# A change to a kernel

A Trainium2 kernel in Tile. Each change is traced through the code before it is run; then its result is given, and at the end why.

## The inputs

From the reference program:

~~~python
D_MODEL = 2048
BATCH = 1
SEQ = 256
DEPTH = 1
ATTN_WIDTH = D_MODEL // 2
HEAD_DIM_ATTN = 128
N_HEADS_ATTN = ATTN_WIDTH // HEAD_DIM_ATTN
DILATION_PATTERNS = ((128, 1), (512, 4), (2048, 16))
RET_WIDTH = D_MODEL // 2
N_HEADS_RET = 4
RET_V_DIM = RET_WIDTH // N_HEADS_RET
RET_QK_DIM = RET_V_DIM // 2
RET_CHUNK = 128
MIX_WIDTH = ATTN_WIDTH + RET_WIDTH
IN_SPLIT_SIZES = (ATTN_WIDTH, ATTN_WIDTH, ATTN_WIDTH, ATTN_WIDTH,
                  N_HEADS_RET * RET_QK_DIM, N_HEADS_RET * RET_QK_DIM, RET_WIDTH, RET_WIDTH)
IN_PROJ_WIDTH = sum(IN_SPLIT_SIZES)
IN_SPLIT_IDX = tuple(int(i) for i in np.cumsum(IN_SPLIT_SIZES)[:-1])
NORM_EPS = 1e-6
MASK_VALUE = -1e30
DEPTH_2 = 2
N_A = DEPTH_2 // 2
N_B = DEPTH_2 - N_A
A_QK_DIM = 128
A_V_DIM = 2 * A_QK_DIM
A_HEADS = D_MODEL // A_V_DIM
A_WIDTH = A_HEADS * A_V_DIM
B_HEAD_DIM = 128
B_HEADS = D_MODEL // B_HEAD_DIM
B_WIDTH = B_HEADS * B_HEAD_DIM
BLOCK = 128
NEG = -1e30
EPS = 1e-5
_drawn_inputs = setup_inputs
def setup_inputs(seed=0):
    out = dict(first_inputs(seed))
    for name, value in second_inputs(seed + 1).items():
        if name != "x":
            out[name + "_2"] = value
    return out
def setup_inputs(seed=0):
    import zlib
    import numpy as np
    out = dict(_drawn_inputs(seed))
    spreads = {}
    factors = {'norm_gain': 8.0,
     'b_ada': 3.62,
     'final_gain': 2.694,
     'b_mod_2': 5.839,
     'a_lam_k2_2': 8.0,
     'a_subln_g_2': 8.0,
     'kv_b_mod_2': 8.0}
    for name, (base, spread) in spreads.items():
        noise = np.random.default_rng([zlib.crc32(name.encode()), seed]).standard_normal(out[name].shape)
        drawn = base * np.exp(spread * noise) if base else spread * noise
        out[name] = __import__('jax').numpy.asarray(drawn.astype(out[name].dtype))
    for name, factor in factors.items():
        out[name] = (out[name] * factor).astype(out[name].dtype)
    return out
~~~

## The kernel

This version passes the check below. Parts that the changes do not touch are left out, as marked.

~~~python
import math
from contextlib import ExitStack
import concourse.bass as bass
import concourse.tile as tile
from concourse import mybir
from concourse.masks import make_identity
from concourse._compat import with_exitstack
F32 = mybir.dt.float32
F32R = mybir.dt.float32r
I32 = mybir.dt.int32
AF = mybir.ActivationFunctionType
ALU = mybir.AluOpType
AX = mybir.AxisListType
P = 128
S = 256
D = 2048
KT = 16
CW = 1024
NEG = -1e30
HUGE = 1e34
QS = 128.0 ** -0.5
ALPHA = 4.0 ** 0.25
LAM_INIT = 0.8 - 0.6 * math.exp(0.0)
RAW_BUFS = 7
# ... lines 25 to 48 stand in the diff
    nc = tc.nc
    PSUM = bass.MemoryType.PSUM
    cst = ctx.enter_context(tc.tile_pool(name="cst", bufs=1))
    stp = ctx.enter_context(tc.tile_pool(name="stp", bufs=SPLIT_BUFS))
    hyp = ctx.enter_context(tc.tile_pool(name="hyp", bufs=HY_BUFS))
    blkp = ctx.enter_context(tc.tile_pool(name="blkp", bufs=15))
    tmp = ctx.enter_context(tc.tile_pool(name="tmp", bufs=2))
    drp = ctx.enter_context(tc.tile_pool(name="drp", bufs=1, space=bass.MemoryType.DRAM))
    pacc = ctx.enter_context(tc.tile_pool(name="pacc", bufs=4, space=PSUM))
    psd = ctx.enter_context(tc.tile_pool(name="psd", bufs=4, space=PSUM))
    pfree = {"ps": 4, "s": 4, "pT": 2, "bias": 2, "hy": HY_BUFS, "blk": 15}
    users = {}
    cnt = [0]
    def uid(s):
        cnt[0] += 1
        return f"{s}{cnt[0]}"
    def ptile():
        return psd.tile([P, 512], F32, tag="ps", name=uid("ps"))
    def blk():
        assert pfree["blk"] > 0
        pfree["blk"] -= 1
        return blkp.tile([P, CW], F32, tag="blk", name=uid("blk"))
    def need_blk(n_):
        return ("wait", lambda: pfree["blk"] >= n_)
    def done(name, n_, total):
        users[name] = users.get(name, 0) + 1
        if users[name] == total:
            pfree["blk"] += n_
    def t_(shape, tag, bufs=2, dt=F32):
        return tmp.tile(shape, dt, tag=tag, name=uid(tag), bufs=bufs)
    def c_(shape, name, dt=F32):
        return cst.tile(shape, dt, tag=name, name=name)
    V, AC, PE, GP = nc.vector, nc.scalar, nc.tensor, nc.gpsimd
    def mm(o, l, r, start, stop):
        PE.matmul(o, l, r, start=start, stop=stop, skip_group_check=True)
    def rsqrt(y, v, n):
        t = t_([P, n], "rsq")
        yi = y.bitcast(I32)
        V.tensor_scalar(yi, v.bitcast(I32), 1, None, op0=ALU.logical_shift_right)
        V.tensor_scalar(yi, yi, -1, 0x5F3759DF, op0=ALU.mult, op1=ALU.add)
        for _ in range(3):
            V.scalar_tensor_tensor(t, y, -0.5, y, op0=ALU.mult, op1=ALU.mult)
            V.tensor_tensor(t, t, v, op=ALU.mult)
            V.scalar_tensor_tensor(y, t, 1.5, y, op0=ALU.add, op1=ALU.mult)
    class Sched:
        def __init__(self):
            self.act, self.queue, self.width, self.freed = [], [], WIDTH, 0
        def add(self, gen, front=False):
            if front:
                self.act.insert(0, [gen, None])
            else:
                self.queue.append(gen)
# ... lines 101 to 135 left out
                return ptile() if arg == "ps" else True
# ... lines 137 to 148 left out
        def until(self, cond):
            n = 0
            while not cond():
                self.tick()
                n += 1
                assert n < 400, "stuck"
    sched = Sched()
    ready = set()
    def when(*keys):
        return ("wait", lambda: all(k in ready for k in keys))
    ident = c_([P, P], "ident")
    make_identity(nc, ident)
    ones = c_([P, P], "ones")
# ... lines 162 to 165 left out
    vc, v1, v2, v3 = c_([P, 32], "vc"), c_([P, 80], "v1"), c_([P, P], "v2"), c_([P, P], "v3")
    cth, cact = c_([P, 32], "cth"), c_([P, 32], "cact")
# ... lines 168 to 179 left out
        AC.activation(cth, vc, AF.Tanh, scale=0.5)
        V.scalar_tensor_tensor(cact, cth, 1.0, vc, op0=ALU.add, op1=ALU.mult)
        V.tensor_scalar(cact, cact, 0.5, None, op0=ALU.mult)
# ... lines 183 to 199 left out
        for i, nm in enumerate(("a_lam_q1_2", "a_lam_k1_2", "a_lam_q2_2", "a_lam_k2_2")):
# ... lines 201 to 207 left out
        return stp.tile([P, CW], F32, tag="raw", name=uid("raw"), bufs=RAW_BUFS)
    xT = c_([P, KT, S], "xT")
    ss = c_([P, 4], "ss")
    rst = c_([P, 512], "rst")
# ... lines 212 to 218 left out
        AC.activation(t, t, AF.Square, accum_out=ss[:, 2 * ti + hf : 2 * ti + hf + 1])
# ... lines 220 to 227 left out
    def broadcast_cols(cols, dst):
        nn = len(cols)
        dg = t_([P, 512], "s", 4)
        for i, c in enumerate(cols):
            V.tensor_scalar(dg[:, i * P : (i + 1) * P], ident, c, None, op0=ALU.mult)
        pb = ptile()
        mm(pb[:, 0 : nn * P], ones, dg[:, 0 : nn * P], True, True)
        AC.copy(dst[:, 0 : nn * P], pb[:, 0 : nn * P])
# ... lines 236 to 238 left out
        for _ in range(4):
# ... lines 240 to 261 left out
        for _ in range(4):
# ... lines 263 to 305 left out
        p_, n_ = shape
# ... lines 307 to 311 left out
        V.tensor_scalar(u, e, 2.0, None, op0=ALU.add)
        V.reciprocal(u, u)
        V.tensor_tensor(u, u, e, op=ALU.mult)
        V.tensor_tensor(e, u, u, op=ALU.mult)
# ... lines 316 to 319 left out
        V.tensor_tensor(w, w, u, op=ALU.mult)
        V.tensor_scalar(u, x, 0.0, None, op0=ALU.min)
# ... lines 322 to 324 left out
    subc = c_([P, 2], "subc")
# ... lines 326 to 338 left out
        V.tensor_scalar(afg, fgain, ALPHA, None, op0=ALU.mult)
# ... lines 340 to 351 left out
        V.tensor_scalar(lam, lam, LAM_INIT, None, op0=ALU.add)
    A1, B1 = c_([P, KT], "A1"), c_([P, KT], "B1")
    A2, B2 = c_([P, KT], "A2"), c_([P, KT], "B2")
    A3, B3 = c_([P, KT], "A3"), c_([P, KT], "B3")
    A4, B4 = c_([P, KT], "A4"), c_([P, KT], "B4")
    g1c, g2c = c_([P, KT], "g1c"), c_([P, KT], "g2c")
# ... lines 358 to 382 left out
        for kt in range(4 * i, 4 * i + 4):
# ... lines 384 to 403 left out
    def mod_ss(w, ccol, A, B, bshift, bscale, gain, beta, key, i):
        v = w.rearrange("(k p) (g n) -> k p g n", p=P, n=D)
        def src(kt):
            return v[kt, :, 0:2, i * 512 : (i + 1) * 512]
        return Slice(src, ccol, lambda sl: shift_scale(sl, i, A, B, bshift, bscale, gain, beta, (key, i)))
    def mod_gate(w, ccol, i, done, row=None):
# ... lines 410 to 414 left out
    ss1 = [mod_ss(w_ada, 0, A1, B1, lambda: bada[:, 0:16], lambda: bada[:, 16:32], lambda: ngain, None, "h1", i)
           for i in range(4)]
    ss2 = [mod_ss(wm0, 16, A2, B2, lambda: v2[:, 0:16], lambda: v2[:, 16:32], lambda: fgain, None, "h2", i)
           for i in range(4)]
    ss3 = [mod_ss(wkv, 16, A3, B3, lambda: v2[:, 96:112], lambda: v2[:, 112:128], lambda: v3[:, 0:16],
                  lambda: v3[:, 16:32], "h3", i) for i in range(4)]
    ss4 = [mod_ss(wm1, 16, A4, B4, lambda: v2[:, 48:64], lambda: v2[:, 64:80], lambda: v3[:, 0:16],
                  lambda: v3[:, 16:32], "h4", i) for i in range(4)]
    gt1 = [mod_gate(w_ada, 0, i, lambda sl, i=i: gate_cols(sl, i, g1c, lambda: bada[:, 32:48], "g1")) for i in range(2)]
    gt2 = [mod_gate(wm0, 16, i, lambda sl, i=i: gate_cols(sl, i, g2c, lambda: v2[:, 32:48], "g2")) for i in range(2)]
    gt3 = [mod_gate(wm1, 16, i, lambda sl, i=i: gate_rows(sl, i),
                    a["b_mod_2"][1:2, 2 * D + i * CW : 2 * D + (i + 1) * CW]) for i in range(2)]
    H = {}
    def hy_tile():
# ... lines 429 to 460 stand in the diff
        def more():
            rest()
            AC.activation(x, x, AF.Identity, bias=ab0[:, kt : kt + 1], scale=ag0[:, kt : kt + 1])
            ready.add(("xa", kt))
        return more
    makers = {"h1": make_h1, "h2": make_h2, "h3": make_h3, "h4": make_h4}
    def need_h(key, kt):
        if (key, kt) not in H:
            if key[0] == "h":
                sched.until(lambda: (key, kt) in ready)
                makers[key](kt)()
            else:
                sched.until(lambda: (key, kt) in H)
# ... lines 474 to 502 stand in the diff
            o = r.banks[0][:, 0:S]
            mm(o, hi[:, w], h[:, 0, :], ck.first and j == 0, False)
            mm(o, hi[:, w], h[:, 1, :], False, False)
            mm(o, lo[:, w], h[:, 0, :], False, ck.last and j == 7)
# ... lines 507 to 559 stand in the diff
            AC.activation(s[:, cs], s[:, cs], AF.Exp, bias=mx[:, i : i + 1], accum_out=sm[:, i : i + 1])
    def biased(s, pscore, bias, groups, mx):
        for cs, i in groups:
            V.tensor_tensor_reduce(s[:, cs], pscore[:, cs], bias[:, cs], 1.0, -3.0e38, ALU.add, ALU.max,
                                   mx[:, i : i + 1])
    FULL = [(slice(0, 256), 0), (slice(256, 512), 1)]
    CAUS = [(slice(0, 256), 0), (slice(256, 384), 1)]
    def gate_feat(kt_key, o, z):
        y = t_([P, S], "w1", W1)
        V.scalar_tensor_tensor(y, o, 0.5, z, op0=ALU.mult, op1=ALU.mult)
        hy = hy_tile()
        AC.copy(hy[:, 0, :], y)
        V.tensor_tensor(hy[:, 1, :], y, hy[:, 0, :].bitcast(F32), op=ALU.subtract)
        H[kt_key] = hy
    def dilated_head(h):
        yield when("dl", "ka", "qa")
        cs = slice((h % 4) * S, (h % 4 + 1) * S)
        q, k = T["qa"][h // 4][:, cs], T["ka"][h // 4][:, cs]
        sc = yield ("get", "ps")
        for ti in range(2):
# ... lines 580 to 622 left out
    def dilated_gate(h):
        yield when("za", ("dil", h))
        yield ("wait", lambda: pfree["hy"] > 0)
        cs = slice((h % 4) * S, (h % 4 + 1) * S)
# ... lines 627 to 632 left out
        for ti, o in ((0, o0), (1, o1)):
# ... lines 634 to 638 left out
        V.tensor_scalar(dst, dst, 0.5, None, op0=ALU.mult)
# ... lines 640 to 643 left out
        cs = slice(h * S, (h + 1) * S)
        q, k = T["qkr"][0][:, cs], T["qkr"][1][:, cs]
        sc = yield ("get", "ps")
# ... lines 647 to 656 left out
        V.tensor_tensor(w, w, s, op=ALU.add)
        yield
        V.scalar_tensor_tensor(s, sc, QS, w, op0=ALU.mult, op1=ALU.mult)
# ... lines 660 to 664 left out
        for ti in range(2):
# ... lines 666 to 674 left out
    def tok_gate(o, rs, z, keys, col):
        yield ("get", "s")
        y = t_([P, 512], "s", 4)
        for ti in range(2):
# ... lines 679 to 689 left out
        yield ("wait", lambda: pfree["hy"] > 1)
        for b in range(2):
            hy = hy_tile()
            src = tr[:, b * S : (b + 1) * S]
# ... lines 694 to 701 left out
        yield ("free", "ps")
    def ret_gate(h):
        yield when("zr", ("ret", h))
        cs = slice(h * S, (h + 1) * S)
        yield from tok_gate([T["qkr"][0][:, cs], T["qkr"][1][:, cs]], rs_ret[:, 2 * h : 2 * h + 2],
                            [T["zr"][0][:, cs], T["zr"][1][:, cs]], [("y1", 8 + 2 * h), ("y1", 9 + 2 * h)], None)
# ... lines 708 to 835 stand in the diff
    def causal_transpose(tr, s):
        for i, c in enumerate((256, 0, 128)):
            PE.transpose(tr[:, i * P : (i + 1) * P], s[:, c : c + P], ident)
    def diff_head(h):
        r_ = h // 4
        yield when(f"dq{r_}", f"dk{r_}", "cz", "cols")
        hh = h % 4
# ... lines 843 to 858 left out
        for m in range(2):
            for cs, i in CAUS:
                AC.activation(s[m][:, cs], s[m][:, cs], AF.Exp, bias=mx[:, 2 * m + i : 2 * m + i + 1],
                              scale=slope, accum_out=sm[:, 2 * m + i : 2 * m + i + 1])
        V.reciprocal(sm, sm)
        V.tensor_scalar(sm[:, 2:4], sm[:, 2:4], lam, None, op0=ALU.mult)
        for cs, i in CAUS:
# ... lines 866 to 883 left out
        cs = slice(hh * S, (hh + 1) * S)
        mm(ov[:, 0:S], pT[:, 0:P], v[0][:, cs], True, True)
        mm(ov[:, S : 2 * S], pT[:, P : 2 * P], v[0][:, cs], True, False)
        mm(ov[:, S : 2 * S], pT[:, 2 * P : 3 * P], v[1][:, cs], False, True)
        done(f"dv{r_}", 2, 4)
        yield ("free", "pT")
        yield
        rows_rms(ov, rs_dif[:, 2 * h : 2 * h + 2], 1e-5, S, qs_[:, base : base + S], qs_[:, base + S : base + 2 * S])
        yield ("free", "ps")
# ... lines 893 to 914 stand in the diff
    def evac_zf(r):
        sched.until(lambda: pfree["blk"] >= 1)
        ft["t"] = blk()
# ... lines 918 to 927 stand in the diff
        logsig(lf, zfs, [16, S])
        V.tensor_tensor_scan(F, ones[0:16, 0:1].to_broadcast([16, S]), lf, 0.0, op0=ALU.mult, op1=ALU.add)
        V.tensor_scalar(lf, F, -1.0, None, op0=ALU.mult)
        nc.sync.dma_start(fdr, lf)
        yield
        pt = yield ("get", "ps")
        for ti in range(2):
            PE.transpose(pt[:, ti * 16 : (ti + 1) * 16], F[:, ti * P : (ti + 1) * P], ident[0:16, 0:16])
        yield
        V.tensor_copy(Fc.rearrange("p t h -> p (t h)"), pt[:, 0:32])
        yield ("free", "ps")
# ... lines 939 to 946 stand in the diff
        yield ("get", "bias")
        nf = t_([P, S], "w1", W1)
        nc.sync.dma_start(nf, fdr[h, :].partition_broadcast(P))
        bias = t_([P, 384], "bias")
        yield
        AC.activation(bias[:, 0:256], nf, AF.Identity, bias=Fc[:, 1, h : h + 1])
        AC.activation(bias[:, 256:384], nf[:, 0:P], AF.Identity, bias=Fc[:, 0, h : h + 1])
        hh = h % 8
        cs = slice((hh % 4) * S, (hh % 4 + 1) * S)
        q, k = T[f"fq{r_}"][hh // 4][:, cs], T[f"fk{r_}"][hh // 4][:, cs]
        sc = yield ("get", "ps")
# ... lines 958 to 988 left out
        done(f"fv{r_}", 2, 8)
        yield ("free", "pT")
        yield
        AC.copy(q, ov[:, 0:S])
        yield ("free", "ps")
# ... lines 994 to 1005 stand in the diff
        yield ("wait", lambda: all(("xa", kt) in ready for kt in range(KT)) and "late" in ready)
        for i in range(2):
            for ti in range(2):
                yield need_blk(1)
                xk[ti, i] = blk()
# ... lines 1011 to 1026 left out
    def evac_out(rng_i):
        def f(r):
            sched.until(lambda: ("g3", rng_i) in ready and ("xk", rng_i) in ready)
            for b in range(4):
                ti, hf = b // 2, b % 2
                cs = slice(hf * 512, (hf + 1) * 512)
                t = t_([P, 512], "th")
                x = xk[ti, rng_i][:, cs]
                V.tensor_tensor(t, r.banks[b], gbc[rng_i][:, cs], op=ALU.mult)
                V.tensor_tensor(x, x, t, op=ALU.add)
                V.bn_stats(bst[:, ti, rng_i * 2 + hf, :], x)
                if rng_i == 1 and hf == 1:
                    finish(ti)
# ... lines 1040 to 1056 left out
    for i in range(2):
        add_range(a["b_w_out_2"][0], i * CW, list(range(KT)), "tok", "y3", evac_out(i))
    gpos["end"] = len(gi)
    plan = []
    def spread(slices, g0, g1):
# ... lines 1062 to 1076 stand in the diff
    n_ = 0
    for kt in range(KT):
        stream.append(("M", ss1[0], kt))
        if kt == 1:
            stream.append(("D", load_1))
            stream.append(("F", use_1))
# ... lines 1083 to 1089 left out
    for g, ck in enumerate(gi):
# ... lines 1091 to 1094 left out
        if g == 4:
            stream.append(("D", load_2))
            stream.append(("F", lambda: sched.add(columns(), front=True)))
    assert p_ == len(plan)
    dma_at = [0]
    use_at = [0]
    prepped = [-1]
# ... lines 1102 to 1108 stand in the diff
            if it[0] in "DF":
                if it[0] == "D":
                    it[1]()
                dma_at[0] += 1
                continue
            if held[0] == RAW_BUFS:
                break
            t = raw()
            held[0] += 1
            if it[0] == "X":
                nc.sync.dma_start(t, xw[:, it[1], it[2] * CW : (it[2] + 1) * CW])
# ... lines 1120 to 1162 stand in the diff
            it[1]()
            return
        t = raws.pop(i)
        if it[0] == "X":
# ... lines 1167 to 1176 stand in the diff
                    GP.memset(sl.acc, 0.0)
                    GP.dma_start(sl.acc[0:1, :], sl.row)
            c = cact[:, sl.ccol + kt : sl.ccol + kt + 1]
            if kt == 0 and sl.row is None:
                V.tensor_scalar(sl.acc, t, c, None, op0=ALU.mult)
            else:
                V.scalar_tensor_tensor(sl.acc, t, c, sl.acc, op0=ALU.mult, op1=ALU.add)
            if kt == KT - 1:
                sched.add(sl.done(sl), front=True)
        else:
            ck, g = it[1], it[2]
            hi = stp.tile([P, CW], F32R, tag="hi", name=uid("hi"))
            lo = stp.tile([P, CW], F32R, tag="lo", name=uid("lo"))
            if ck.kind == "zf":
                src = t[:, 0:128].rearrange("p (k n) -> p k n", k=8)
                hv = hi.rearrange("p (k n) -> p k n", k=8)[:, :, 0:16]
                lv = lo.rearrange("p (k n) -> p k n", k=8)[:, :, 0:16]
# ... lines 1194 to 1197 left out
            else:
                AC.copy(hi, t)
                rest = begin_h(g - LEAD) if g >= LEAD else []
# ... lines 1201 to 1224 left out
    for h in range(8):
        sched.add(diff_gate(h))
    sched.add(forget())
    for h in range(16):
        sched.add(fox_head(h))
    for h in range(16):
# ... lines 1231 to 1237 stand in the diff
        drop.setdefault(g, []).append(key)
# ... lines 1239 to 1248 stand in the diff
        if g == gpos["o3"] - 16:
# ... lines 1250 to 1258 stand in the diff
            r.evac(r)
        sched.tick()
_INS = ["x", "c", "norm_gain", "w_ada", "b_ada", "w_in", "w_out", "ret_decay_logit_f", "ret_decay_logit_b",
        "final_gain", "c_2", "w_mod_2", "b_mod_2", "ln_g_2", "ln_b_2", "a_w_in_2", "a_w_out_2", "a_lam_q1_2",
        "a_lam_k1_2", "a_lam_q2_2", "a_lam_k2_2", "a_subln_g_2", "kv_w_mod_2", "kv_b_mod_2", "kv_w_2", "kv_b_f_2",
# ... lines 1264 to 1280 left out
~~~

## The check

Each version is built for the chip and then run in the instruction-level simulator with its race detector on. The run must end, and the outputs must be finite and agree with the reference within bounds. A version can fail by a data race, a semaphore race, a deadlock, NaN or inf, wrong values, a read of memory that it has not written, or a refusal by the build. The simulator fills memory that was never written with NaN and refuses most reads of bytes that still belong to an earlier tile. Tile gives a tile its slot at its first write; tiles of one tag take their slots in the order in which the code first writes them, while other ready work may be reordered; a deadlock over slots is found when the kernel is built. The race detector takes semaphore waits and drains, with what follows from them, as order. Queue order serves between TensorE's matmuls and transposes, except in the row-tile case below; on another engine it does not order a compute instruction's write after an earlier compute instruction's read, whatever the distance. It also counts as data races, when nothing orders them, two engines on one PSUM bank and 32-partition quadrant, reads included; two matmuls from different row tiles of one tiling mode into one bank and quadrant; and two Pool instructions in which different Q7 cores both read or both write the same 16 partitions, the cores being counted from each operand's start partition. A wait on an engine's compute instruction covers its earlier compute instructions. Most reads of SBUF or PSUM bytes last written under another tensor's name are refused, padding included.

## Change 1, to the kernel above

~~~diff
--- before.py
+++ after.py
@@ -25,24 +25,35 @@
 SPLIT_BUFS = 3
 HY_BUFS = 18
 LEAD = 2
-PE_SLICES = lambda ss1, gt1, ss2, gt2, ss3, ss4: []
 WIDTH = 4
 W1 = 5
 HLEAD = 2
-PE_LAG = -1
-PHASES2, NPH2 = ((0, 8), (8, 16)), 4
-PHASES = ((0, 4), (4, 8), (8, 16))
+SEGS1 = ((range(7), 0, 4), (range(7), 4, 8), (range(7), 8, 16))
+SEGS2 = ((range(4), 0, 8), (range(4), 8, 16), (range(4, 8), 0, 16))
+SEGS3 = ((range(4), 0, 16),)
+SEGS4 = ((range(4), 0, 16),)
+WIDTH = 4
+W1 = 5
+HLEAD = 2
+SEGS1 = ((range(7), 0, 4), (range(7), 4, 8), (range(7), 8, 16))
+SEGS2 = ((range(4), 0, 8), (range(4), 8, 16), (range(4, 8), 0, 16))
+SEGS3 = ((range(4), 0, 16),)
+SEGS4 = ((range(4), 0, 16),)
+PLAN = (("ss1", 1, 4, "p", 0, "p", 52), ("gt1", 0, 2, "p", 56, "o1", 10), ("ss2", 0, 2, "o1", -4, "a", -5),
+        ("ss2", 2, 4, "a", 0, "a", 28), ("gt2", 0, 2, "a", 32, "a", 60), ("ss3", 0, 4, "a", 60, "b", -16),
+        ("ss4", 0, 1, "b", -16, "b", -4), ("ss4", 1, 4, "b", 4, "b2", -4), ("gt3", 0, 1, "b2", 8, "o3", -4),
+        ("gt3", 1, 2, "o3", 0, "o3", 20))
 class Slice:
     def __init__(self, src, ccol, done, row=None):
         self.src, self.ccol, self.done, self.row = src, ccol, done, row
         self.acc = None
-        self.pe = False
 class Chunk:
-    def __init__(self, src, kt, rng, first, last, kind):
-        self.src, self.kt, self.rng, self.first, self.last, self.kind = src, kt, rng, first, last, kind
+    def __init__(self, src, kts, rng, first, last, kind):
+        self.src, self.kts, self.rng, self.first, self.last, self.kind = src, kts, rng, first, last, kind
+        self.width = CW // len(kts)
 class Range:
-    def __init__(self, kind, evac, act):
-        self.kind, self.evac, self.act = kind, evac, act
+    def __init__(self, kind, evac, act, nb):
+        self.kind, self.evac, self.act, self.nb = kind, evac, act, nb
         self.banks = None
 @with_exitstack
 def two_block_kernel(ctx: ExitStack, tc: tile.TileContext, a: dict, out: bass.AP):
@@ -429,32 +440,39 @@
         assert pfree["hy"] > 0
         pfree["hy"] -= 1
         return hyp.tile([P, 2, S], F32R, tag="hy", name=uid("hy"))
-    def affine_split(key, t, A, B, kt):
+    def affine_split(key, t, A, B, kt, fast=False):
         h = hy_tile()
         hf = t_([P, S], "w1", W1)
         H[key, kt] = h
+        sc, bi = A[:, kt : kt + 1], B[:, kt : kt + 1]
         def rest():
-            AC.activation(hf, t, AF.Identity, bias=B[:, kt : kt + 1], scale=A[:, kt : kt + 1])
-            AC.copy(h[:, 0, :], hf)
+            if fast:
+                AC.activation(h[:, 0, :], t, AF.Identity, bias=bi, scale=sc)
+            AC.activation(hf, t, AF.Identity, bias=bi, scale=sc)
+            if not fast:
+                AC.copy(h[:, 0, :], hf)
             V.tensor_tensor(h[:, 1, :], hf, h[:, 0, :].bitcast(F32), op=ALU.subtract)
         return rest
     def make_h1(kt):
         t = t_([P, S], "w1", W1)
         V.tensor_tensor(t, xT[:, kt, :], rst[:, 0:S], op=ALU.mult)
         return affine_split("h1", t, A1, B1, kt)
-    def make_h2(kt):
+    def make_h2(kt, rs=None):
         t = t_([P, S], "w1", W1)
-        V.tensor_tensor(t, xT[:, kt, :], rst[:, 0:S], op=ALU.mult)
-        rest = affine_split("h2", t, A2, B2, kt)
+        V.tensor_tensor(t, xT[:, kt, :], rst[:, 0:S] if rs is None else rs, op=ALU.mult)
+        rest = affine_split("h2", t, A2, B2, kt, rs is not None)
         def more():
             rest()
             AC.activation(xT[:, kt, :], t, AF.Copy, scale=afg[:, kt : kt + 1])
         return more
-    def make_h3(kt):
+    def center_h3(kt):
+        V.tensor_tensor(xT[:, kt, :], xT[:, kt, :], rst[:, S : 2 * S], op=ALU.add)
+    def make_h3(kt, rs=None):
         x = xT[:, kt, :]
-        V.tensor_tensor(x, x, rst[:, 0:S], op=ALU.mult)
-        V.tensor_tensor(x, x, rst[:, S : 2 * S], op=ALU.add)
-        return affine_split("h3", x, A3, B3, kt)
+        if rs is None:
+            center_h3(kt)
+        V.tensor_tensor(x, x, rst[:, 0:S] if rs is None else rs, op=ALU.mult)
+        return affine_split("h3", x, A3, B3, kt, rs is not None)
     def make_h4(kt):
         x = xT[:, kt, :]
         rest = affine_split("h4", x, A4, B4, kt)
@@ -474,29 +492,37 @@
     def begin_h(g):
         rest = []
         for c2 in gi[g : g + 1 + HLEAD]:
-            k2 = (c2.rng.act, c2.kt)
-            if c2.kind != "zf" and k2[0] == stage[0] and k2 not in H and k2 in ready and pfree["hy"] > 0 and len(rest) < 2:
-                rest.append(makers[k2[0]](c2.kt))
+            for kt in c2.kts:
+                k2 = (c2.rng.act, kt)
+                if (c2.kind != "zf" and k2[0] == stage[0] and k2 not in H and k2 in ready and pfree["hy"] > 0
+                        and len(rest) < 2):
+                    rest.append(makers[k2[0]](kt))
         return rest
     def mm_feat(r, ck, hi, lo):
-        h = H[r.act, ck.kt]
-        for f in range(8):
-            o = r.banks[f // 2][:, (f % 2) * S : (f % 2 + 1) * S]
-            w = slice(f * P, (f + 1) * P)
-            mm(o, hi[:, w], h[:, 0, :], ck.first and f % 2 == 0, False)
-            mm(o, hi[:, w], h[:, 1, :], False, False)
-            mm(o, lo[:, w], h[:, 0, :], False, ck.last)
+        for j, kt in enumerate(ck.kts):
+            h = H[r.act, kt]
+            for f in range(ck.width // P):
+                o = r.banks[f // 2][:, (f % 2) * S : (f % 2 + 1) * S]
+                w = slice(j * ck.width + f * P, j * ck.width + (f + 1) * P)
+                mm(o, hi[:, w], h[:, 0, :], ck.first and j == 0 and f % 2 == 0, False)
+                mm(o, hi[:, w], h[:, 1, :], False, False)
+                mm(o, lo[:, w], h[:, 0, :], False, ck.last and kt == ck.kts[-1])
     def mm_tok(r, ck, hi, lo):
-        h = H[r.act, ck.kt]
-        for b in range(4):
-            tk = slice((b // 2) * P, (b // 2 + 1) * P)
-            w = slice((b % 2) * 512, (b % 2 + 1) * 512)
-            mm(r.banks[b], h[:, 0, tk], hi[:, w], ck.first, False)
-            mm(r.banks[b], h[:, 0, tk], lo[:, w], False, False)
-            mm(r.banks[b], h[:, 1, tk], hi[:, w], False, ck.last)
+        n_ = min(ck.width, 512)
+        for j, kt in enumerate(ck.kts):
+            h = H[r.act, kt]
+            for ti in range(2):
+                tk = slice(ti * P, (ti + 1) * P)
+                for c in range(ck.width // n_):
+                    e = (ti * ck.width + c * n_) // 512
+                    o0 = (ti * ck.width + c * n_) % 512
+                    o = r.banks[e][:, o0 : o0 + n_]
+                    w = slice(j * ck.width + c * n_, j * ck.width + (c + 1) * n_)
+                    mm(o, h[:, 0, tk], hi[:, w], ck.first and j == 0 and o0 == 0, False)
+                    mm(o, h[:, 0, tk], lo[:, w], False, False)
+                    mm(o, h[:, 1, tk], hi[:, w], False, ck.last and kt == ck.kts[-1])
     def mm_zf(r, ck, hi, lo):
-        for j in range(8):
-            kt = ck.kt + j
+        for j, kt in enumerate(ck.kts):
             need_h(r.act, kt)
             h = H[r.act, kt]
             w = slice(j * P, (j + 1) * P)
@@ -507,53 +533,50 @@
     stream = []
     gi = []
     stage = [""]
-    def add_range(w, c0, kts, kind, act, evac):
-        r = Range(kind, evac, act)
-        for n_, kt in enumerate(kts):
-            gi.append(Chunk(w[kt * P : (kt + 1) * P, c0 : c0 + CW], kt, r, n_ == 0, n_ == len(kts) - 1, kind))
-    def store_copy(slots, scale=1.0, key=None):
-        def f(r):
-            for b in range(4):
-                AC.activation(slots[b // 2][:, (b % 2) * 512 : (b % 2 + 1) * 512], r.banks[b], AF.Copy, scale=scale)
-            if key:
-                ready.add(key)
-        return f
+    def add_range(w, c0, kts, kind, act, evac, per=1):
+        n_ = CW // per
+        r = Range(kind, evac, act, 4 // per)
+        wv = w.rearrange("(k p) n -> p k n", p=P)
+        for i in range(0, len(kts), per):
+            k = kts[i : i + per]
+            gi.append(Chunk(wv[:, k[0] : k[0] + per, c0 : c0 + n_], k, r, i == 0, i + per == len(kts), kind))
+    def add_segs(w, ranges, segs, act, evac):
+        for idx, k0, k1 in segs:
+            for i in idx:
+                name, c0, kind, scale = ranges[i]
+                add_range(w, c0, list(range(k0, k1)), kind, act, evac(name, scale, k0 == 0, k1 == KT))
     def gate_bank(dst):
         th = t_([P, 512], "th")
         AC.activation(th, dst, AF.Tanh, scale=0.5)
         V.scalar_tensor_tensor(dst, th, 1.0, dst, op0=ALU.add, op1=ALU.mult)
     T = {}
     w_in = a["w_in"][0]
-    R1 = [("ka", 1024, "feat", 1.0), ("qa", 0, "feat", QS), ("va", 2048, "tok", 1.0), ("qkr", 4096, "feat", 1.0),
+    QS2 = [QS * 2.0 ** (h + 1) for h in range(8)]
+    R1 = [("ka", 1024, "feat", 1.0), ("qa", 0, "feat", QS2), ("va", 2048, "tok", 1.0), ("qkr", 4096, "feat", 1.0),
           ("vr", 5120, "tok", 1.0), ("za", 3072, "feat", 1.0), ("zr", 6144, "tok", 1.0)]
-    def evac1(name, ph, scale):
+    def proj_evac(name, scale, first, last):
         def f(r):
-            if ph == 0:
+            if first:
                 sched.until(lambda: pfree["blk"] >= 2)
                 T[name] = [blk(), blk()]
-            n_ = 512 if scale == 1.0 else S
-            for e in range(4 * 512 // n_):
-                b, o = e * n_ // 512, e * n_ % 512
-                c = e * n_ % CW
+            n_ = 512 if not isinstance(scale, list) else 2048 // len(scale)
+            for e in range(2048 // n_):
+                b, o, c = e * n_ // 512, e * n_ % 512, e * n_ % CW
                 src, dst = r.banks[b][:, o : o + n_], T[name][b // 2][:, c : c + n_]
-                sc = scale if scale == 1.0 else scale * 2.0 ** (e + 1)
-                if ph == 0:
+                sc = scale[e] if isinstance(scale, list) else scale
+                if first:
                     AC.activation(dst, src, AF.Copy, scale=sc)
                 elif sc != 1.0:
                     V.scalar_tensor_tensor(dst, src, sc, dst, op0=ALU.mult, op1=ALU.add)
                 else:
                     V.tensor_tensor(dst, src, dst, op=ALU.add)
-            if ph == len(PHASES) - 1:
-                if name[0] == "z":
-                    for b in range(4):
-                        gate_bank(T[name][b // 2][:, (b % 2) * 512 : (b % 2 + 1) * 512])
+                if last and name[0] in "zg" and (o + n_) % 512 == 0:
+                    gate_bank(T[name][b // 2][:, (b % 2) * 512 : (b % 2 + 1) * 512])
+            if last:
                 ready.add(name)
         return f
-    gpos = {}
-    for ph, (k0, k1) in enumerate(PHASES):
-        gpos["p", ph] = len(gi)
-        for name, c0, kind, scale in R1:
-            add_range(w_in, c0, list(range(k0, k1)), kind, "h1", evac1(name, ph, scale))
+    gpos = {"p": 0}
+    add_segs(w_in, R1, SEGS1, "h1", proj_evac)
     def softmax_tail(s, groups, mx, sm, base=0):
         V.tensor_scalar(mx, mx, -1.0, None, op0=ALU.mult)
         for cs, i in groups:
@@ -708,128 +731,161 @@
         done("qkr", 2, 4)
         done("zr", 2, 4)
     sums = {}
-    def residual(r, rng_i, g, b):
-        k0 = rng_i * 8 + 2 * b
-        for j in range(2):
-            x = xT[:, k0 + j, :]
-            V.scalar_tensor_tensor(x, r.banks[b][:, j * S : (j + 1) * S], g[:, k0 + j : k0 + j + 1], x,
-                                   op0=ALU.mult, op1=ALU.add)
-        return xT[:, k0 : k0 + 2, :], k0 == 0
+    def residual(r, k0, g):
+        for b in range(r.nb):
+            for j in range(2):
+                k = k0 + 2 * b + j
+                x = xT[:, k, :]
+                V.scalar_tensor_tensor(x, r.banks[b][:, j * S : (j + 1) * S], g[:, k : k + 1], x,
+                                       op0=ALU.mult, op1=ALU.add)
+    def pair(k0, b):
+        return xT[:, k0 + 2 * b : k0 + 2 * b + 2, :].rearrange("p k t -> p (k t)")
+    def diag(dst, col, on_act=False):
+        if on_act:
+            AC.activation(dst, ident, AF.Copy, scale=col)
+        else:
+            V.tensor_scalar(dst, ident, col, None, op0=ALU.mult)
     def token_cols(Sx, o, first=True, last=True, zero=True):
         for ti in range(2):
             for j in range(2):
                 mm(o[:, ti * P : (ti + 1) * P], Sx[:, j * S + ti * P : j * S + (ti + 1) * P], ones,
                    first and ti == 0 and j == 0 and zero, last and j == 1)
-    def evac_rms(rng_i):
+    def evac_rms(k0):
+        last = k0 == KT - 2
         def f(r):
-            sched.until(lambda: ("g1", rng_i) in ready)
-            if rng_i == 0:
-                sched.until(lambda: pfree["blk"] >= 1)
+            sched.until(lambda: ("g1", k0 // 8) in ready)
+            residual(r, k0, g1c)
+            if k0 == 0:
                 sums["s2"] = blk()[:, 0:512]
+                sched.add(more(r), front=True)
+                return
             S2 = sums["s2"]
-            if rng_i == 1:
+            if last:
                 po = ptile()
                 token_cols(S2, po, True, False)
-            for b in range(4):
-                x, first = residual(r, rng_i, g1c, b)
-                xf = x.rearrange("p k t -> p (k t)")
-                if rng_i == 1:
-                    sq = t_([P, 512], "s", 4)
-                    AC.activation(sq, xf, AF.Square)
-                    token_cols(sq, po, False, b == 3)
-                elif first:
+                sq = t_([P, 512], "s", 4)
+                AC.activation(sq, pair(k0, 0), AF.Square)
+                token_cols(sq, po, False, True)
+                v = c_([P, 2], "vv1")
+                y = c_([P, 2], "rr1")
+                V.tensor_scalar(v, po[:, 0:256:128], 1.0 / D, 1e-6, op0=ALU.mult, op1=ALU.add)
+                rsqrt(y, v, 2)
+                dg = t_([P, 512], "s", 4)
+                diag(dg[:, 0:P], y[:, 0:1])
+                diag(dg[:, P:S], y[:, 1:2], True)
+                pb = ptile()
+                mm(pb[:, 0:S], ones, dg[:, 0:S], True, True)
+                for kt in range(2):
+                    if ("h2", kt) in ready:
+                        makers["h2"](kt, pb[:, 0:S])()
+                AC.copy(rst[:, 0:S], pb[:, 0:S])
+                pfree["blk"] += 1
+            else:
+                sched.add(more(r), front=True)
+        def more(r):
+            S2 = sums["s2"]
+            for b in range(r.nb):
+                yield
+                xf = pair(k0, b)
+                if k0 == 0 and b == 0:
                     AC.activation(S2, xf, AF.Square)
                 else:
                     sq = t_([P, 512], "th")
                     AC.activation(sq, xf, AF.Square)
                     V.tensor_tensor(S2, S2, sq, op=ALU.add)
-            if rng_i == 1:
-                v = c_([P, 2], "vv1")
-                y = c_([P, 2], "rr1")
-                V.tensor_scalar(v, po[:, 0:256:128], 1.0 / D, 1e-6, op0=ALU.mult, op1=ALU.add)
-                rsqrt(y, v, 2)
-                broadcast_cols([y[:, 0:1], y[:, 1:2]], rst)
-                pfree["blk"] += 1
         return f
-    def evac_ln(rng_i):
+    def evac_ln(k0):
+        last = k0 == KT - 2
         def f(r):
-            sched.until(lambda: ("g2", rng_i) in ready)
-            if rng_i == 0:
-                sched.until(lambda: pfree["blk"] >= 2)
+            sched.until(lambda: ("g2", k0 // 8) in ready and (k0 == 0 or "m0" in ready))
+            residual(r, k0, g2c)
+            if k0 == 0:
+                t = blk()
                 sums["m0"] = blk()[:, 0:S]
-                t = blk()
                 sums["s1"], sums["s2"] = t[:, 0:512], t[:, 512:1024]
+            if not last:
+                sched.add(more(r), front=True)
+                return
+            S1, S2 = sums["s1"], sums["s2"]
+            po = ptile()
+            token_cols(S1, po, True, False)
+            token_cols(S2, po[:, 256:512], True, False, False)
+            xf = pair(k0, 0)
+            sq = t_([P, 512], "s", 4)
+            AC.activation(sq, xf, AF.Square)
+            token_cols(xf, po, False, True)
+            token_cols(sq, po[:, 256:512], False, True)
+            md = c_([P, 2], "md")
+            v = c_([P, 2], "vv2")
+            y = c_([P, 2], "rr2")
+            w = c_([P, 2], "ww2")
+            V.tensor_scalar(md, po[:, 0:256:128], -1.0 / D, None, op0=ALU.mult)
+            dg = t_([P, 512], "s", 4)
+            pb = [ptile(), ptile()]
+            for i in range(2):
+                diag(dg[:, S + i * P : S + (i + 1) * P], md[:, i : i + 1], True)
+            mm(pb[0][:, 0:S], ones, dg[:, S : 2 * S], True, True)
+            AC.copy(rst[:, S : 2 * S], pb[0][:, 0:S])
+            V.tensor_tensor(w, md, md, op=ALU.mult)
+            V.tensor_scalar(v, po[:, 256:512:128], 1.0 / D, 1e-5, op0=ALU.mult, op1=ALU.add)
+            V.tensor_tensor(v, v, w, op=ALU.subtract)
+            rsqrt(y, v, 2)
+            diag(dg[:, 0:P], y[:, 0:1])
+            diag(dg[:, P:S], y[:, 1:2], True)
+            mm(pb[1][:, 0:S], ones, dg[:, 0:S], True, True)
+            first = [kt for kt in range(2) if ("h3", kt) in ready]
+            for kt in first:
+                center_h3(kt)
+            for kt in first:
+                makers["h3"](kt, pb[1][:, 0:S])()
+            AC.copy(rst[:, 0:S], pb[1][:, 0:S])
+            pfree["blk"] += 2
+        def more(r):
             m0, S1, S2 = sums["m0"], sums["s1"], sums["s2"]
-            if rng_i == 1:
-                po = ptile()
-                token_cols(S1, po, True, False)
-                token_cols(S2, po[:, 256:512], True, False, False)
-            for b in range(4):
-                x, first = residual(r, rng_i, g2c, b)
-                if first:
-                    pm = ptile()
-                    for j in range(2):
-                        mm(pm[:, 0:S], ones, xT[:, j, :], j == 0, j == 1)
-                    AC.activation(m0, pm[:, 0:S], AF.Copy, scale=1.0 / S)
-                V.tensor_tensor(x, x, m0[:, None, :].to_broadcast([P, 2, S]), op=ALU.subtract)
-                xf = x.rearrange("p k t -> p (k t)")
-                if rng_i == 1:
-                    sq = t_([P, 512], "s", 4)
-                    AC.activation(sq, xf, AF.Square)
-                    token_cols(xf, po, False, b == 3)
-                    token_cols(sq, po[:, 256:512], False, b == 3)
-                elif first:
+            sub = lambda xf: V.tensor_tensor(xf.rearrange("p (k t) -> p k t", k=2),
+                                             xf.rearrange("p (k t) -> p k t", k=2),
+                                             m0[:, None, :].to_broadcast([P, 2, S]), op=ALU.subtract)
+            if k0 == 0:
+                yield
+                yield
+                pm = yield ("get", "ps")
+                for j in range(2):
+                    mm(pm[:, 0:S], ones, xT[:, j, :], j == 0, j == 1)
+                yield
+                AC.activation(m0, pm[:, 0:S], AF.Copy, scale=1.0 / S)
+                yield ("free", "ps")
+                yield
+                for b in range(4):
+                    sub(pair(8, b))
+                    if b % 2:
+                        yield
+                ready.add("m0")
+            for b in range(r.nb):
+                yield
+                xf = pair(k0, b)
+                if k0 == 0:
+                    sub(xf)
+                if k0 == 0 and b == 0:
                     V.tensor_copy(S1, xf)
                     AC.activation(S2, xf, AF.Square)
                 else:
                     sq = t_([P, 512], "th")
                     AC.activation(sq, xf, AF.Square)
                     V.tensor_tensor(S1, S1, xf, op=ALU.add)
+                    yield
                     V.tensor_tensor(S2, S2, sq, op=ALU.add)
-            if rng_i == 1:
-                md = c_([P, 2], "md")
-                v = c_([P, 2], "vv2")
-                y = c_([P, 2], "rr2")
-                w = c_([P, 2], "ww2")
-                V.tensor_scalar(md, po[:, 0:256:128], 1.0 / D, None, op0=ALU.mult)
-                V.tensor_tensor(w, md, md, op=ALU.mult)
-                V.tensor_scalar(v, po[:, 256:512:128], 1.0 / D, 1e-5, op0=ALU.mult, op1=ALU.add)
-                V.tensor_tensor(v, v, w, op=ALU.subtract)
-                rsqrt(y, v, 2)
-                V.scalar_tensor_tensor(w, md, -1.0, y, op0=ALU.mult, op1=ALU.mult)
-                broadcast_cols([y[:, 0:1], y[:, 1:2], w[:, 0:1], w[:, 1:2]], rst)
-                pfree["blk"] += 2
         return f
+    def add_out(w, act, evac):
+        add_range(w, 0, list(range(KT)), "feat", act, evac(0))
+        for k0 in (8, 10, 12, 14):
+            add_range(w, k0 * P, list(range(KT)), "feat", act, evac(k0), 4)
     gpos["o1"] = len(gi)
-    for i in range(2):
-        add_range(a["w_out"][0], i * CW, list(range(KT)), "feat", "y1", evac_rms(i))
+    add_out(a["w_out"][0], "y1", evac_rms)
     wa = a["a_w_in_2"][0]
-    def evac2(name, kind, scale=1.0, first=True, last=True):
-        def f(r):
-            if first:
-                sched.until(lambda: pfree["blk"] >= 2)
-                T[name] = [blk(), blk()]
-            for b in range(4):
-                dst = T[name][b // 2][:, (b % 2) * 512 : (b % 2 + 1) * 512]
-                sc = scale[b] if isinstance(scale, list) else scale
-                if first:
-                    AC.activation(dst, r.banks[b], AF.Copy, scale=sc)
-                else:
-                    V.scalar_tensor_tensor(dst, r.banks[b], sc, dst, op0=ALU.mult, op1=ALU.add)
-                if kind == "z":
-                    gate_bank(dst)
-            if last:
-                ready.add(name)
-        return f
     gpos["a"] = len(gi)
-    QS2 = [QS * 2.0 ** (h + 1) for h in range(8)]
-    R2 = [("v0", 4096, "tok", 1.0), ("v1", 5120, "tok", 1.0), ("q0", 0, "feat", QS2[0:4]), ("k0", 2048, "feat", 1.0),
-          ("q1", 1024, "feat", QS2[4:8]), ("k1", 3072, "feat", 1.0), ("g0", 6144, "tok", 1.0), ("g1", 7168, "tok", 1.0)]
-    for k0, k1 in PHASES2:
-        for name, c0, kind, scale in R2[0:NPH2]:
-            add_range(wa, c0, list(range(k0, k1)), kind, "h2", evac2("d" + name, "", scale, k0 == 0, k1 == KT))
-    for name, c0, kind, scale in R2[NPH2:]:
-        add_range(wa, c0, list(range(KT)), kind, "h2", evac2("d" + name, "z" if name[0] == "g" else "", scale))
+    R2 = [("dv0", 4096, "tok", 1.0), ("dv1", 5120, "tok", 1.0), ("dq0", 0, "feat", QS2[0:4]), ("dk0", 2048, "feat", 1.0),
+          ("dq1", 1024, "feat", QS2[4:8]), ("dk1", 3072, "feat", 1.0), ("gd0", 6144, "tok", 1.0), ("gd1", 7168, "tok", 1.0)]
+    add_segs(wa, R2, SEGS2, "h2", proj_evac)
     def causal_scores(sc, q, k):
         mm(sc[:, 0:256], q[:, P : 2 * P], k, True, True)
         mm(sc[:, 256:384], q[:, 0:P], k[:, 0:P], True, True)
@@ -893,22 +949,21 @@
         ready.add(("dif", h))
     def diff_gate(h):
         r_, hh = h // 4, h % 4
-        yield when(f"dg{r_}", ("dif", h))
+        yield when(f"gd{r_}", ("dif", h))
         base = (hh % 2) * 512
         o = T[f"dq{r_}"][hh // 2]
         cs = slice(hh * S, (hh + 1) * S)
         yield from tok_gate([o[:, base : base + S], o[:, base + S : base + 2 * S]], rs_dif[:, 2 * h : 2 * h + 2],
-                            [T[f"dg{r_}"][0][:, cs], T[f"dg{r_}"][1][:, cs]], [("y2", 2 * h), ("y2", 2 * h + 1)], subc)
+                            [T[f"gd{r_}"][0][:, cs], T[f"gd{r_}"][1][:, cs]], [("y2", 2 * h), ("y2", 2 * h + 1)], subc)
         done(f"dq{r_}", 2, 4)
-        done(f"dg{r_}", 2, 4)
+        done(f"gd{r_}", 2, 4)
     gpos["o2"] = len(gi)
-    for i in range(2):
-        add_range(a["a_w_out_2"][0], i * CW, list(range(KT)), "feat", "y2", evac_ln(i))
+    add_out(a["a_w_out_2"][0], "y2", evac_ln)
     kvw = a["kv_w_2"]
     wb = a["b_w_in_2"][0]
     gpos["b"] = len(gi)
-    for name, c0, kind in (("fv0", 2048, "tok"), ("fv1", 3072, "tok"), ("fk0", 0, "feat"), ("fk1", 1024, "feat")):
-        add_range(kvw, c0, list(range(KT)), kind, "h3", evac2(name, ""))
+    R3 = [("fv0", 2048, "tok", 1.0), ("fv1", 3072, "tok", 1.0), ("fk0", 0, "feat", 1.0), ("fk1", 1024, "feat", 1.0)]
+    add_segs(kvw, R3, SEGS3, "h3", proj_evac)
     Fc = c_([P, 2, 16], "Fc")
     ft = {}
     fdr = drp.tile([16, S], F32, tag="fdr", name="fdr")
@@ -918,10 +973,10 @@
         zfs = ft["t"][0:16, 0:S]
         AC.activation(zfs, r.banks[0][0:16, 0:S], AF.Identity, bias=bfc)
         ready.add("zf")
-    rz = Range("zf", evac_zf, "h3")
+    rz = Range("zf", evac_zf, "h3", 1)
     kvz = kvw.rearrange("(k p) n -> p k n", p=P)
     for j in range(2):
-        gi.append(Chunk(kvz[:, 8 * j : 8 * j + 8, 4096:4112], 8 * j, rz, j == 0, j == 1, "zf"))
+        gi.append(Chunk(kvz[:, 8 * j : 8 * j + 8, 4096:4112], list(range(8 * j, 8 * j + 8)), rz, j == 0, j == 1, "zf"))
     def forget():
         yield when("zf")
         zfs, F, lf = (ft["t"][0:16, i * S : (i + 1) * S] for i in range(3))
@@ -939,8 +994,8 @@
         pfree["blk"] += 1
         ready.add("F")
     gpos["b2"] = len(gi)
-    for name, c0, scale in (("fq0", 0, QS), ("fq1", 1024, QS), ("fg0", 2048, 1.0), ("fg1", 3072, 1.0)):
-        add_range(wb, c0, list(range(KT)), "feat", "h4", evac2(name, "z" if name[1] == "g" else "", scale))
+    R4 = [("fq0", 0, "feat", QS), ("fq1", 1024, "feat", QS), ("gf0", 2048, "feat", 1.0), ("gf1", 3072, "feat", 1.0)]
+    add_segs(wb, R4, SEGS4, "h4", proj_evac)
     def fox_head(h):
         r_ = h // 8
         yield when("F", f"fq{r_}", f"fk{r_}")
@@ -994,12 +1049,12 @@
         ready.add(("fox", h))
     def fox_gate(h):
         r_, hh = h // 8, h % 8
-        yield when(f"fg{r_}", ("fox", h))
+        yield when(f"gf{r_}", ("fox", h))
         yield ("wait", lambda: pfree["hy"] > 0)
         cs = slice((hh % 4) * S, (hh % 4 + 1) * S)
-        gate_feat(("y3", h), T[f"fq{r_}"][hh // 4][:, cs], T[f"fg{r_}"][hh // 4][:, cs])
+        gate_feat(("y3", h), T[f"fq{r_}"][hh // 4][:, cs], T[f"gf{r_}"][hh // 4][:, cs])
         done(f"fq{r_}", 2, 8)
-        done(f"fg{r_}", 2, 8)
+        done(f"gf{r_}", 2, 8)
     xk = {}
     lnr = {}
     def tok_residual():
@@ -1062,15 +1117,9 @@
         items = [(sl, kt) for sl in slices for kt in range(KT)]
         for n_, it in enumerate(items):
             plan.append((g0 + (g1 - g0) * n_ / len(items), it))
-    for sl in PE_SLICES(ss1, gt1, ss2, gt2, ss3, ss4):
-        sl.pe = True
-    spread(ss1[1:4], gpos["p", 0], gpos["p", 2] - 4)
-    spread(gt1 + ss2[0:2], gpos["p", 2], gpos["a"] - 5)
-    spread(ss2[2:4], gpos["a"], gpos["a"] + 28)
-    spread(gt2 + ss3 + ss4[0:1], gpos["a"] + 32, gpos["b"] - 6)
-    spread(ss4[1:4], gpos["b"] + 4, gpos["b2"] - 4)
-    spread(gt3[0:1], gpos["b2"] + 8, gpos["o3"] - 4)
-    spread(gt3[1:2], gpos["o3"], gpos["o3"] + 24)
+    sls = {"ss1": ss1, "ss2": ss2, "ss3": ss3, "ss4": ss4, "gt1": gt1, "gt2": gt2, "gt3": gt3}
+    for nm, i0, i1, g0, o0, g1, o1 in PLAN:
+        spread(sls[nm][i0:i1], gpos[g0] + o0, gpos[g1] + o1)
     plan.sort(key=lambda t: t[0])
     stream.append(("D", load_c))
     stream.append(("F", use_c))
@@ -1102,7 +1151,6 @@
     raws = {}
     parts = {}
     held = [0]
-    late_mm = []
     def issue():
         while dma_at[0] < len(stream):
             it = stream[dma_at[0]]
@@ -1120,43 +1168,15 @@
             elif it[0] == "M":
                 s_ = it[1].src(it[2])
                 nc.sync.dma_start(t.rearrange("p (g n) -> p g n", n=s_.shape[-1]) if len(s_.shape) == 3 else t, s_)
-            elif it[1].kind == "zf":
-                nc.sync.dma_start(t[:, 0:128].rearrange("p (k n) -> p k n", k=8), it[1].src)
             else:
-                nc.sync.dma_start(t, it[1].src)
+                n_ = it[1].src.shape
+                nc.sync.dma_start(t[:, 0 : n_[1] * n_[2]].rearrange("p (k n) -> p k n", k=n_[1]), it[1].src)
             raws[dma_at[0]] = t
             dma_at[0] += 1
-    def mod_pe(sl, kt, t):
-        if sl.acc is None:
-            sched.until(lambda: pfree["ps"] > 0)
-            pfree["ps"] -= 1
-            sl.bank = ptile()
-            sl.acc = True
-            V.memset(sl.bank, 0.0)
-        c = cact[:, sl.ccol + kt : sl.ccol + kt + 1]
-        for hf in range(2):
-            g = 2 * (kt % 2) + hf
-            mm(sl.bank[32 * g : 32 * g + 1, :], c, t[:, hf * 512 : (hf + 1) * 512], kt < 2, kt >= KT - 2)
-        held[0] -= 1
-        if kt == KT - 1:
-            sched.add(mod_pe_done(sl), front=True)
-    def mod_pe_done(sl):
-        yield
-        yield ("get", "bias")
-        sl.acc = t_([P, 512], "bias")
-        AC.copy(sl.acc, sl.bank)
-        yield ("free", "ps")
-        yield
-        yield from sl.done(sl)
-        yield ("free", "bias")
     def consume():
         i = use_at[0]
         use_at[0] += 1
         it = stream[i]
-        while it[0] in "XMG" and i not in raws:
-            assert late_mm
-            mod_pe(*late_mm.pop(0)[1:])
-            issue()
         if it[0] == "D":
             return
         if it[0] == "F":
@@ -1167,10 +1187,6 @@
             use_x(t, it[1], it[2])
         elif it[0] == "M":
             sl, kt = it[1], it[2]
-            if sl.pe:
-                late_mm.append((prepped[0] + PE_LAG, sl, kt, t))
-                issue()
-                return
             if kt == 0:
                 sl.acc = tmp.tile([P, CW], F32, tag="acc", name=uid("acc"), bufs=2)
                 if sl.row is not None:
@@ -1231,7 +1247,7 @@
         sched.add(fox_gate(h))
     last_use = {}
     for g, ck in enumerate(gi):
-        for kt in range(ck.kt, ck.kt + (8 if ck.kind == "zf" else 1)):
+        for kt in ck.kts:
             last_use[ck.rng.act, kt] = g
     drop = {}
     for key, g in last_use.items():
@@ -1239,10 +1255,6 @@
     for g, ck in enumerate(gi):
         while prepped[0] < min(g + LEAD, len(gi) - 1):
             consume()
-        while len(late_mm) > 1 and late_mm[1][0] <= g:
-            for _ in range(2):
-                mod_pe(*late_mm.pop(0)[1:])
-            issue()
         r = ck.rng
         if r.act[0] == "h":
             stage[0] = r.act
@@ -1250,9 +1262,10 @@
             ready.add("late")
             sched.add(tok_residual(), front=True)
         if ck.kind != "zf":
-            need_h(r.act, ck.kt)
+            for kt in ck.kts:
+                need_h(r.act, kt)
         if r.banks is None:
-            r.banks = [pacc.tile([P, 512], F32, tag="acc", name=uid("pa")) for _ in range(1 if ck.kind == "zf" else 4)]
+            r.banks = [pacc.tile([P, 512], F32, tag="acc", name=uid("pa")) for _ in range(r.nb)]
         mms[ck.kind](r, ck, *parts.pop(g))
         pfree["hy"] += len(drop.get(g, ()))
         if ck.last:
~~~

### Trace

1. Inventory, in diff order.
- Constants: PHASES, PHASES2, NPH2, PE_SLICES and PE_LAG go. SEGS1 to SEGS4 and PLAN come; WIDTH, W1 and HLEAD are repeated with the same values.
- Classes: `Chunk` takes a list `kts` and a width; `Range` takes `nb` (PSUM banks); `Slice.pe` goes.
- `affine_split`, `make_h2`, `make_h3`: optional `rs` in PSUM and a `fast` order; `center_h3`.
- `begin_h`, `mm_feat`, `mm_tok`, `mm_zf`: loops over `kts`.
- `add_range` with `per`, `add_segs`, `proj_evac` for evac1/evac2.
- `residual`, `evac_rms`, `evac_ln`: one 8-block range, then four 2-block ranges; the statistics move to generators `more`.
- Renames dg to gd and fg to gf; spread from PLAN; matmul slices removed; DMA shapes; drop and bank loops.

2. Chunk shapes. With per=1, `wv[:, k[0]:k[0]+1, c0:c0+1024]` is [128,1,1024]. With per=4, `n_` is 256 and the source is [128,4,256], so `t[:, 0 : n_[1] * n_[2]]` is 1024 columns in both cases, and `AC.copy(hi, t)` reads only written bytes. For zf, 8*16=128 columns as before. All shapes agree.

3. PSUM start flags. For per=4, `nb` is 1 and f runs over 0 and 1. First chunk, j=0: f=0 starts on columns 0:256 and clears the bank's bits; f=1 has no start and overwrites 256:512 because its bits are clear. Then j=1..3 accumulate; a middle chunk has no start; the last stops at kt==kts[-1]. This is the single-`first_mm` idiom the Trainium skill allows on its PSUM page for groups on disjoint columns. For per=1, `f // 2` covers four banks as before. In `mm_tok` with width 1024, e = 2*ti+c and o0 = 0, the old bank map.

4. Banks. The first output range takes four of the four `acc` slots; range k0=8 takes one and waits for bank 0's evacuation. Do the late generators still read those banks? `more` uses only `r.nb` of `r`, so each bank is finished inside `residual`.

5. `proj_evac`. qa has eight scales, n_=256, sc=QS*2^(e+1), equal to the former value. dq0 has four scales, n_=512, one per bank, as before. `gate_bank` runs for za, zr, gd0, gd1, gf0 and gf1 only; no other name starts with z or g. The printed users of the gates follow the rename. (o+n_)%512==0 holds once per bank.

6. PLAN against use. p=0; the segments give 28+28+56, so o1=112; o1 has 16+4*4=32 chunks, so a=144; SEGS2 gives 64+64, so o2=272, b=304, b2=370, o3=434. `need_h` only ticks, so each slice must be consumed in time. ss1 ends by 52 and kt 12 is wanted at 60. gt1[0] ends near 89 and gt1[1] by 122; they are wanted at 127 and 131. ss2[1] ends by 139 and kt 4 is wanted at 148. ss2[2] and ss2[3] end by 158 and 172, wanted at 176 and 180. gt2 ends by 204, wanted at 287; ss3 by 288, wanted from 304; ss4[0] by 300. gt3[1] ends by 454, wanted at 465. All are early enough.

7. Tag acc, two buffers. From 108 gt1[1] and ss2[0] interleave; ss2[1] first writes near 123.5, after gt1[1]'s last item near 120. Its slot waits for gt1[1]'s gate generator, which was added at the front. That generator's readers need nothing from ss2[1], so no cycle is visible; its body is left out.

8. `evac_rms`. At g=127 `blk()` is called with no wait. Every y1 gate has by then entered H, so almost all of the 14 projection blocks are back; one is enough. `more` for k0=0 yields, then b=0 writes S2 on the second tick, and k0=8 arrives four chunks later, so S2 is written before it is added to. The k0=12 generator enters at 139 and adds on its second tick, before the last evacuation at 143. The last pair is squared inside `f`, into a tile `sq`. The sum is complete if ticks advance each active generator; the body of `tick` is left out, but front insertion puts these first.

9. `evac_ln`, first range at G=287. Can k0=8 add into S1 before `V.tensor_copy(S1, xf)`? Ticks at G to G+3 are 1 to 4; evacuation at G+4 runs ticks until "m0", about tick 7, where the k0=0 generator stands at the yield before b=0. Tick 8 takes `more(8)` to its first yield and then `more(0)` through the copy. Tick 9 does the first addition. The opening `yield` in each generator closes this. `more(0)` then needs two ticks per pair and ends near tick 14, at G+10; k0=12 enters at G+12 and ends at G+14; S1 and S2 are read at G+16.

10. Is m0 removed exactly once from every block? k 8..15 are lowered by `sub(pair(8, b))` before "m0" is set, and their residual is added only after it. k 0..7 get `sub(xf)` in the loop. The pm matmul reads xT 0 and 1 before their subtraction. Each block is shifted once.

11. Statistics. md is now minus the mean; its square is unaffected. rst[S:2S] holds −mean, `center_h3` adds it, then x is multiplied by rs: (x−mean)*rs, equal to the old form. Blocks 0 and 1 take pb directly and enter H, so later calls skip them; the others use rst with the same two steps. For h2 likewise.

12. Operands. `V.tensor_tensor(t, xT, pb)` has one PSUM input, within the VectorE rule in the Trainium skill. `diag` on ScalarE uses Copy with a pointer scale, already used with afg. VectorE and ScalarE both read pb; Tile serializes two engines on one bank of a tensor. In `fast`, h[:,0] and hf are both written before the subtraction.

13. Slots. Uncounted `ps` tiles: po and pb[0] are live together; pb[1] is first written after po's last read, so two at a time, against four. ss4[0] ends at 300 and at 303 should leave at most a bank or so in use. hy: drops precede `evac`, so all y tiles are returned before `hy_tile`. w1: two blocks take four of five. th: k0=0 and the newest generator hold one each across a yield, two slots. No SBUF tag grows.

14. Removed matmul slices: PE_SLICES returned an empty list, so `late_mm` was always empty and no live wait goes with it.

15. Weighing. No fault was found on the printed lines. The riskiest new access is the read of S1 and S2 in the last `evac_ln` with no explicit wait on the generators; the tick counts, with `front=True` and the "m0" wait, put every addition before it. The forecast is a pass, the remaining doubt lying in the unseen `tick` body and slot timing.

Verdict before the run: it passes the check (chance of passing: 80 in 100).

### Result

The version passed the check.

## Why change 1 passed

A near version deadlocked:

~~~text
DeadlockException: Deadlock detected!
Tile acc730_4062 (needed by I-4063, InstTensorScalarPtr from kernel.py::1205) is waiting for a slot of tag 'acc' of pool 'tmp' (bufs=1); all of that tag's slots are held by acc576_3278.
Tile raw731_4064 (needed by I-4065, InstDMACopy from kernel.py::1177) is waiting for a slot of tag 'raw' of pool 'stp' (bufs=8); all of that tag's slots are held by raw678_3816, raw680_3849, raw683_3855, raw691_3907, raw713_3995, raw716_4001, raw728_4045, raw729_4060.
If the tiles on a line above must be live at the same time, raise bufs= for their tag or give some of them another tag.
  line 1300, in kernel: with tile.TileContext(nc) as tc:
~~~

From that version to this one:

~~~diff
--- before.py
+++ after.py
@@ -22,5 +22,5 @@
 ALPHA = 4.0 ** 0.25
 LAM_INIT = 0.8 - 0.6 * math.exp(0.0)
-RAW_BUFS = 8
+RAW_BUFS = 7
 SPLIT_BUFS = 3
 HY_BUFS = 18
@@ -33,8 +33,4 @@
 SEGS3 = ((range(4), 0, 16),)
 SEGS4 = ((range(4), 0, 16),)
-PLAN = (("ss1", 1, 4, "p", 0, "p", 52), ("gt1", 0, 2, "p", 56, "p", 98), ("ss2", 0, 2, "p", 98, "a", -5),
-        ("ss2", 2, 4, "a", 0, "a", 28), ("gt2", 0, 2, "a", 32, "a", 60), ("ss3", 0, 4, "a", 60, "b", -16),
-        ("ss4", 0, 1, "b", -16, "b", -4), ("ss4", 1, 4, "b", 4, "b2", -4), ("gt3", 0, 1, "b2", 8, "o3", -4),
-        ("gt3", 1, 2, "o3", 0, "o3", 20))
 WIDTH = 4
 W1 = 5
@@ -1178,8 +1174,4 @@
             raws[dma_at[0]] = t
             dma_at[0] += 1
-    def mod_done(sl):
-        yield from sl.done(sl)
-        held[0] -= 1
-        issue()
     def consume():
         i = use_at[0]
@@ -1197,5 +1189,5 @@
             sl, kt = it[1], it[2]
             if kt == 0:
-                sl.acc = tmp.tile([P, CW], F32, tag="acc", name=uid("acc"), bufs=1)
+                sl.acc = tmp.tile([P, CW], F32, tag="acc", name=uid("acc"), bufs=2)
                 if sl.row is not None:
                     GP.memset(sl.acc, 0.0)
@@ -1204,11 +1196,8 @@
             if kt == 0 and sl.row is None:
                 V.tensor_scalar(sl.acc, t, c, None, op0=ALU.mult)
-            elif kt < KT - 1:
+            else:
                 V.scalar_tensor_tensor(sl.acc, t, c, sl.acc, op0=ALU.mult, op1=ALU.add)
-            else:
-                V.scalar_tensor_tensor(t, t, c, sl.acc, op0=ALU.mult, op1=ALU.add)
-                sl.acc = t
-                sched.add(mod_done(sl), front=True)
-                return
+            if kt == KT - 1:
+                sched.add(sl.done(sl), front=True)
         else:
             ck, g = it[1], it[2]
~~~

The most fragile place is the new overlap in PLAN. With o1=112 and a=144, `("gt1", 0, 2, "p", 56, "o1", 10)` spans 56 to 122 and `("ss2", 0, 2, "o1", -4, "a", -5)` spans 108 to 139. After `plan.sort`, ss2[0] therefore makes its first write to its accumulator near 108, while gt1[1], begun near 89, still has accumulations to come until about 120. Two accumulators must live at once. `bufs=2` on tag "acc" of `tmp` allows that. The third, ss2[1], starts near 123.5, after gt1[1]'s last item.

The near version gave that tag `bufs=1`. Its message says acc730 waits for the one slot, held by acc576. Likely these are ss2[0] and gt1[1], the only overlapping pair in PLAN; the message does not name the slices. The PLAN lines that the diff removes were rebound by the later PLAN, so both versions run the same schedule. The rule, from the message and Tile's slot order, is that a slot is freed only after its tile's last access. Here the remaining accumulations come after the waiting first write in VectorE's order, which `tc.manual_schedule()` keeps as written.

Moving the last sum into `t` spared the accumulator only the gate's read, not the interleaving. It also kept a raw tile until `mod_done` finished, but every held raw tile in the message is numbered after acc576, so the last tile of a slice finished before acc576 began is not among them. The raw line is likely a consequence.

On a chip. No chip run of this version is shown, and a pass in the simulator leaves that open.

The trace in hindsight. The forecast was right. Step 7 decided it: two buffers, interleaving from 108, gt1[1]'s last item near 120 and ss2[1] at 123.5. Recounted: 56+66*31/32 is 119.9 and 108+31*16/32 is 123.5. Step 15 ranked the S1 and S2 reads as the main risk, whereas the near run points to the slot count of step 7.

Steps 8 and 9 rested on the left-out `tick` body: both need each tick to advance every active generator, and step 9's tick numbers also depend on whether "get" and "free" each cost a tick. Step 7 rested on the left-out gate generator. The pass settles for the simulator that the sums, the slot timing and the single-bank ranges hold.

To carry over. When a change moves work into overlapping ranges of a schedule, compute the start and end of each slice and count the accumulators of one tag alive at once against its `bufs`. Moving only the last write to another tile does not remove that overlap.
